# A change to a kernel

A Trainium2 kernel in Tile. Each change is traced through the code before it is run; then its result is given, and at the end why.

## The reference

~~~python
import numpy as np
def setup_inputs():
    B, C, H, W = 8, 64, 256, 256
    return {"x": np.random.randn(B, C, H, W).astype(np.float32)}
def reference(x):
    B, C, H, W = x.shape
    pH, pW = 8, 8
    oH, oW = H // pH, W // pW
    x_r = x.reshape(B, C, oH, pH, oW, pW)
    pooled = x_r.max(axis=(3, 5))
    upsampled = np.repeat(np.repeat(pooled, pH, axis=2), pW, axis=3)
    return (x - upsampled).astype(np.float32)
import numpy as _np_drawn
_drawn = setup_inputs
def setup_inputs():
    _np_drawn.random.seed(95305849)
    return _drawn()
~~~

## The kernel

This version passes the check below.

~~~python
from contextlib import ExitStack
import concourse.bass as bass
import concourse.tile as tile
from concourse import bass_utils, mybir
from concourse._compat import with_exitstack
F32 = mybir.dt.float32
ROW = 2048
CHUNKS = [2] + [6] * 20 + [2, 2, 1, 1]
@with_exitstack
def kernel_body(
    ctx: ExitStack,
    tc: tile.TileContext,
    x: bass.AP,
    out: bass.AP,
):
    nc = tc.nc
    P = nc.NUM_PARTITIONS
    B, C, H, W = x.shape
    pH = pW = 8
    oW = W // pW
    x_rows = x.rearrange("b c (oh ph) w -> (b c oh) (ph w)", ph=pH)
    out_rows = out.rearrange("b c (oh ph) w -> (b c oh) (ph w)", ph=pH)
    assert sum(CHUNKS) * P == x_rows.shape[0]
    big = max(CHUNKS)
    data = ctx.enter_context(tc.tile_pool(name="data", bufs=4))
    small = ctx.enter_context(tc.tile_pool(name="small", bufs=4))
    at = 0
    for R in CHUNKS:
        src = x_rows[at : at + P * R].rearrange("(p r) d -> p (r d)", r=R)
        dst = out_rows[at : at + P * R].rearrange("(p r) d -> p (r d)", r=R)
        at += P * R
        dat = data.tile([P, big * ROW], F32, name="dat")[:, : R * ROW]
        pooled = small.tile([P, big * oW], F32, name="pooled")[:, : R * oW]
        nc.sync.dma_start(out=dat, in_=src)
        wins = dat.rearrange("p (r ph ow pw) -> p r ph ow pw", r=R, ph=pH, ow=oW)
        tops = pooled.rearrange("p (r ow) -> p r ow", r=R)
        if R == 1:
            nc.vector.tensor_reduce(
                out=tops[:, 0],
                in_=wins[:, 0].rearrange("p ph ow pw -> p ow ph pw"),
                axis=mybir.AxisListType.XY,
                op=mybir.AluOpType.max,
            )
        else:
            nc.vector.tensor_reduce(
                out=tops,
                in_=wins.rearrange("p r ph ow pw -> p r ow ph pw"),
                axis=mybir.AxisListType.XY,
                op=mybir.AluOpType.max,
            )
        for r in range(R):
            nc.vector.tensor_tensor(
                out=wins[:, r],
                in0=wins[:, r],
                in1=tops[:, r].unsqueeze(1).unsqueeze(3).to_broadcast([P, pH, oW, pW]),
                op=mybir.AluOpType.subtract,
            )
        nc.scalar.dma_start(out=dst, in_=dat)
_INS = ['x']
_OUTS = [((8, 64, 256, 256), 'float32')]
def kernel(**inputs):
    import numpy as _np
    import concourse.bacc as _bacc
    import concourse.tile as _tile
    from concourse import mybir as _mybir
    from concourse.bass_utils import run_bass_kernel_spmd as _run
    nc = _bacc.Bacc("TRN2", target_bir_lowering=False, num_devices=1)
    arrays, args = {}, []
    for name in _INS:
        a = _np.ascontiguousarray(inputs[name])
        if a.dtype.kind in "iu":
            a = a.astype(_np.int64)
        arrays[f"in_{name}_dram"] = a
        args.append(nc.dram_tensor(f"in_{name}_dram", a.shape, _mybir.dt.from_np(a.dtype), kind="ExternalInput").ap())
    for i, (shape, dtype) in enumerate(_OUTS):
        dt = _mybir.dt.from_np(_np.dtype(dtype))
        args.append(nc.dram_tensor(f"out_{i}_dram", shape, dt, kind="ExternalOutput").ap())
    with _tile.TileContext(nc) as tc:
        kernel_body(tc, *args)
    r = _run(nc, [arrays], core_ids=[0])
    got = tuple(r.results[0][f"out_{i}_dram"] for i in range(len(_OUTS)))
    return got[0]
~~~

## The check

Each version is built for the chip and then run in the instruction-level simulator with its race detector on. The run must end, and the outputs must be finite and agree with the reference within bounds. A version can fail by a data race, a semaphore race, a deadlock, NaN or inf, wrong values, a read of memory that it has not written, or a refusal by the build. The simulator fills memory that was never written with NaN and refuses most reads of bytes that still belong to an earlier tile. Tile gives a tile its slot at its first write; tiles of one tag take their slots in the order in which the code first writes them, while other ready work may be reordered; a deadlock over slots is found when the kernel is built.

## Change 1, to the kernel above

~~~diff
--- before.py
+++ after.py
@@ -5,7 +5,11 @@
 from concourse._compat import with_exitstack
 F32 = mybir.dt.float32
 ROW = 2048
-CHUNKS = [2] + [6] * 20 + [2, 2, 1, 1]
+HEAD = [[2, 2]]
+SIZE = 4
+ROUNDS = 5
+TAIL = [2, 1, 1]
+SLOTS = 6
 @with_exitstack
 def kernel_body(
     ctx: ExitStack,
@@ -18,44 +22,100 @@
     B, C, H, W = x.shape
     pH = pW = 8
     oW = W // pW
+    HEADS = len(HEAD)
     x_rows = x.rearrange("b c (oh ph) w -> (b c oh) (ph w)", ph=pH)
     out_rows = out.rearrange("b c (oh ph) w -> (b c oh) (ph w)", ph=pH)
-    assert sum(CHUNKS) * P == x_rows.shape[0]
-    big = max(CHUNKS)
-    data = ctx.enter_context(tc.tile_pool(name="data", bufs=4))
-    small = ctx.enter_context(tc.tile_pool(name="small", bufs=4))
-    at = 0
-    for R in CHUNKS:
-        src = x_rows[at : at + P * R].rearrange("(p r) d -> p (r d)", r=R)
-        dst = out_rows[at : at + P * R].rearrange("(p r) d -> p (r d)", r=R)
-        at += P * R
-        dat = data.tile([P, big * ROW], F32, name="dat")[:, : R * ROW]
-        pooled = small.tile([P, big * oW], F32, name="pooled")[:, : R * oW]
-        nc.sync.dma_start(out=dat, in_=src)
-        wins = dat.rearrange("p (r ph ow pw) -> p r ph ow pw", r=R, ph=pH, ow=oW)
-        tops = pooled.rearrange("p (r ow) -> p r ow", r=R)
-        if R == 1:
-            nc.vector.tensor_reduce(
-                out=tops[:, 0],
-                in_=wins[:, 0].rearrange("p ph ow pw -> p ow ph pw"),
-                axis=mybir.AxisListType.XY,
-                op=mybir.AluOpType.max,
-            )
-        else:
-            nc.vector.tensor_reduce(
-                out=tops,
-                in_=wins.rearrange("p r ph ow pw -> p r ow ph pw"),
-                axis=mybir.AxisListType.XY,
-                op=mybir.AluOpType.max,
-            )
+    sizes = [sum(h) for h in HEAD] + [SIZE] * (ROUNDS * SLOTS) + [sum(TAIL)]
+    assert sum(sizes) * P == x_rows.shape[0] and max(sizes) == SIZE
+    starts = [P * sum(sizes[:i]) for i in range(len(sizes))]
+    data = ctx.enter_context(tc.tile_pool(name="data", bufs=1))
+    dats = [data.tile([P, SIZE * ROW], F32, name=f"dat{i}") for i in range(SLOTS)]
+    tops = [data.tile([P, SIZE * oW], F32, name=f"tops{i}") for i in range(SLOTS)]
+    pieces = sum(len(h) for h in HEAD)
+    first = [tc.alloc_semaphore(f"first{i}") for i in range(pieces)]
+    loaded = [tc.alloc_semaphore(f"loaded{i}") for i in range(SLOTS)]
+    stored = [tc.alloc_semaphore(f"stored{i}") for i in range(SLOTS)]
+    reduced = tc.alloc_semaphore("reduced")
+    ready = tc.alloc_semaphore("ready")
+    def dram(rows, i):
+        n = sizes[i]
+        return rows[starts[i] : starts[i] + P * n].rearrange("(p r) d -> p (r d)", r=n)
+    def cuts(parts):
+        lo = 0
+        for R in parts:
+            yield lo, R
+            lo += R
+    def pool_and_subtract(slot, lo, R, wait, taken):
+        part = dats[slot][:, lo * ROW : (lo + R) * ROW]
+        wins = part.rearrange("p (r ph ow pw) -> p r ph ow pw", r=R, ph=pH, ow=oW)
+        maxs = tops[slot][:, lo * oW : (lo + R) * oW].rearrange("p (r ow) -> p r ow", r=R)
+        if wait is not None:
+            nc.vector.wait_ge(wait, 16)
+        nc.vector.tensor_reduce(
+            out=maxs if R > 1 else maxs[:, 0],
+            in_=(
+                wins.rearrange("p r ph ow pw -> p r ow ph pw")
+                if R > 1
+                else wins[:, 0].rearrange("p ph ow pw -> p ow ph pw")
+            ),
+            axis=mybir.AxisListType.XY,
+            op=mybir.AluOpType.max,
+        ).then_inc(reduced, 1)
+        nc.vector.wait_ge(reduced, 1)
         for r in range(R):
-            nc.vector.tensor_tensor(
+            sub = nc.vector.tensor_tensor(
                 out=wins[:, r],
                 in0=wins[:, r],
-                in1=tops[:, r].unsqueeze(1).unsqueeze(3).to_broadcast([P, pH, oW, pW]),
+                in1=maxs[:, r].unsqueeze(1).unsqueeze(3).to_broadcast([P, pH, oW, pW]),
                 op=mybir.AluOpType.subtract,
             )
-        nc.scalar.dma_start(out=dst, in_=dat)
+            if r == 0 and R > 1:
+                sub.then_inc(reduced, -1)
+            elif r == 1 and r < R - 1 and taken is not None:
+                sub.then_inc(taken, -16)
+        sub.then_inc(ready, 1)
+        if R == 1:
+            nc.vector.sem_inc(reduced, -1)
+    last = len(sizes) - 1
+    with tc.tile_critical(no_gpsimd_drain=True):
+        landed = [0] * SLOTS
+        k = 0
+        for i in range(len(sizes)):
+            slot = i % SLOTS
+            if landed[slot]:
+                nc.sync.wait_ge(stored[slot], 16 * landed[slot])
+            parts = HEAD[i] if i < HEADS else [sizes[i]]
+            for lo, R in cuts(parts):
+                part = slice(lo * ROW, (lo + R) * ROW)
+                nc.sync.dma_start(out=dats[slot][:, part], in_=dram(x_rows, i)[:, part]).then_inc(
+                    first[k] if i < HEADS else loaded[slot], 16
+                )
+                k += 1
+            landed[slot] += len(TAIL) if i == last else len(parts)
+        done = 0
+        for i in range(len(sizes)):
+            slot = i % SLOTS
+            for lo, R in cuts(HEAD[i] if i < HEADS else TAIL if i == last else [SIZE]):
+                part = slice(lo * ROW, (lo + R) * ROW)
+                done += 1
+                nc.scalar.wait_ge(ready, done)
+                nc.scalar.dma_start(
+                    out=dram(out_rows, i)[:, part], in_=dats[slot][:, part]
+                ).then_inc(stored[slot], 16)
+        k = 0
+        for i in range(HEADS):
+            for lo, R in cuts(HEAD[i]):
+                pool_and_subtract(i, lo, R, first[k], None)
+                k += 1
+        with nc.vector.Fori(0, ROUNDS):
+            for j in range(SLOTS):
+                slot = (HEADS + j) % SLOTS
+                pool_and_subtract(slot, 0, SIZE, loaded[slot], loaded[slot])
+        for lo, R in cuts(TAIL):
+            pool_and_subtract(last % SLOTS, lo, R, loaded[last % SLOTS] if lo == 0 else None, None)
+        for n in range(SLOTS):
+            slot = (last + 1 + n) % SLOTS
+            nc.sync.wait_ge(stored[slot], 16 * landed[slot])
 _INS = ['x']
 _OUTS = [((8, 64, 256, 256), 'float32')]
 def kernel(**inputs):
~~~

### Trace

1. The hunks, in order.
- Constants: `CHUNKS` gives way to `HEAD = [[2, 2]]`, `SIZE = 4`, `ROUNDS = 5`, `TAIL = [2, 1, 1]`, `SLOTS = 6`.
- Setup: `sizes`, `starts`; one pool with `bufs=1` holds six `dat{i}` and six `tops{i}`; semaphores `first0`, `first1`, `loaded0..5`, `stored0..5`, `reduced`, `ready`.
- Helpers `dram` and `cuts` form DRAM views and pieces.
- `pool_and_subtract`: reduce, then subtracts on VectorE, with hand-written waits, increments and decrements.
- A `tile_critical` block: loads on sync, stores on scalar, compute on vector with a `Fori` loop, final waits on `stored`.

2. Shapes and space. `sizes` = [4] + [4]×30 + [4]: 32 chunks, sum 128; 128×128 = 16384 = 8×64×32 rows, so the assert holds. Each `dat` tile is 4×2048×4 B = 32 KiB; six give 192 KiB. Each `tops` is 4×32×4 = 512 B; six give 3 KiB. Total 195 KiB, well under the roughly 208 KiB usable. The names differ, so each tile has its own tag and slot.

3. Indices. `dram(rows, i)` is [128, 4×2048]; `part` slices the same columns in DRAM and SBUF, so a piece with `lo = 2, R = 2` covers rows 2 and 3 of every partition on both sides. Chunk i uses slot i % 6. The loop's j-th body uses slot (1+j) % 6: round 0 covers chunks 1..6 as slots 1,2,3,4,5,0, and round 4 ends on chunk 30, slot 0. `last` = 31, slot 1. `tops` is written by the reduce before the subtracts read it, and every output row is stored once.

4. Slot reuse, `stored`. Chunk 0 has two parts, so `landed[0]` = 2. Chunk 6 waits `stored[0] >= 32`, both head stores. Chunk 12 waits 48, chunk 30 waits 96, the final wait is 112. Slot 1: chunk 7 waits 16, chunk 31 waits 80, then `landed[1]` = 8 and the final wait is 128 over five stores plus three tail stores. Can a later store fill an earlier count? A later store of a slot needs the load that sits behind that very wait, so each wait value is the full total of the stores that can exist. Closed by `nc.sync.wait_ge(stored[slot], 16 * landed[slot])`.

5. `first`. Each head load has its own semaphore; `k` restarts at 0 for the vector part; waits of 16 match `first0` and `first1`. No sharing.

6. `loaded`. Chunk 1: the load adds 16, vector waits 16, subtract r = 1 carries `then_inc(taken, -16)` since 1 < 3. Can the next load's increment come before the decrement? The load of chunk 7 waits on `stored[1]`, whose store waits on `ready`, raised by subtract r = 3 at completion. The Trainium skill, page "PSUM — Partial Sum Buffer", states that the VectorE queue is strict FIFO and that engine-attached updates fire at completion. The decrement thus precedes the reload through the chain `ready`, `stored`. Can the next wait on the same semaphore see the old 16? It comes six chunks later, behind five waits on other semaphores and five rounds of `reduced`, each met by a later reduce's completion. The value there is 0 until the new load lands. Slot 0 first uses `loaded0` at chunk 6, from 0. Chunk 31 waits once at `lo == 0` and leaves 16; the later tail pieces follow in the same queue behind that wait.

7. `ready`. One increment per piece: 2 + 30 + 3 = 35; scalar waits `done` = 1..35 in the same piece order. It only climbs, from one engine. For R = 2 the last subtract is r = 1, the `elif` is false, so it carries only `ready`. For R = 1, r = 0 carries only `ready`. No instruction gets two updates. Does `ready` on the last subtract cover the earlier ones? They ran before it in the same FIFO pipe, and the store reads after its completion.

8. `reduced`, R > 1. Head piece 0: reduce makes it 1, `wait_ge(reduced, 1)` passes, subtract r = 0 returns it to 0 at its completion, subtract r = 1 follows. Piece 1: wait `first1`, reduce, `wait_ge(reduced, 1)`. Can this second wait be met by the stale 1 of piece 0? No wait lies between the decrement and this wait that observes subtract r = 0 finished: `first1` is raised by a DMA alone. The Trainium skill, page "VectorE: DVE Perf Modes", says a held instruction waits for earlier ones only on a change of quadrant, which is absent here, but also that the next op, if held, does not start until the pipe drains, and that one intervening op removes a stale read. Between the decrement and the next use stand subtract r = 1 and the next reduce. If the wait gates the following subtract at the head of the engine queue, the decrement has fired two instructions earlier and only the new reduce meets it. If the detector demands a semaphore edge for same-engine order, the decrement is unordered with the wait. The placing of the decrement on r = 0 leaves at least two instructions of margin everywhere with R > 1, including across the loop's back edge.

9. `reduced`, R = 1, the last two tail pieces. Piece `lo = 2`: reduce to 1, wait, subtract with `ready`, then `nc.vector.sem_inc(reduced, -1)`. This is a sequencer update, which does not wait for completion of earlier work. It does follow `wait_ge(reduced, 1)` in the same stream. As a wait of its own, that blocks the sequencer until the value is 1; the decrement then gives 0 before the reduce of piece `lo = 3` is even issued, and the last wait sees only that reduce. If instead the wait were folded onto the subtract and evaluated in the engine queue, the decrement could run ahead of it, and the wait would be missed. How the builder lowers `wait_ge` and `sem_inc` is not among the printed lines. As printed, the order is wait, subtract, decrement, reduce, wait, and it is sound. A negative amount on `sem_inc` is also a builder matter; the Trainium skill does not say.

10. Same-engine hazards. The reduce of a later chunk overwrites `tops[slot]` read six chunks earlier, with completed `reduced` rounds between. Head and tail pieces use disjoint columns of `dats` and `tops`. Both inputs of each subtract start at partition 0, so the quadrant hang does not apply. All operands are SBUF, fp32; the `Fori` body uses static addresses only.

11. Deadlock? Loads 0..5 are free; load i waits on store i−6, which waits on compute i−6, which waits on load i−6. The chain runs backwards only. The final waits match the counts of step 4, so the output lands before the block ends.

12. Weighing. Space, indices and counts agree, and no fault is certain. The riskiest access is the up-and-down semaphore `reduced`, whose decrement is ordered with the next wait only by vector program order; it is closed by `nc.vector.wait_ge(reduced, 1)` standing before each decrement and by the instructions between the decrement and the next wait. A semaphore race there is the likeliest failure if one comes. The forecast is a pass, with moderate confidence.

Verdict before the run: it passes the check (chance of passing: 57 in 100).

### Result

The version failed with a semaphore race.

~~~text
SemaphoreRace: DVE (I-208) waits for semaphore $114 reduced >= 1 but is not ordered after DVE (I-204) (decremented it to 0), which can make it false again: on hardware the wait may pass before that, after it, or never.
~~~

## Trying a fix

The message says that I-208 waits for `reduced` >= 1 without being ordered after the decrement on I-204. The distance fits the two head pieces, likely with I-204 as subtract r = 0 of the first: then come subtract r = 1, the wait on `first1`, the reduce, and `nc.vector.wait_ge(reduced, 1)` as I-208. `first1` is raised by a DMA, so nothing there observes I-204 finished, and the old 1 can satisfy I-208. Step 8 saw this, but let queue distance stand for order. `sub.then_inc(reduced, -1)` sets it off, in every piece with R > 1, the loop included. A repair must put the decrement before the next wait in the waiting sequencer's own stream. Directly after `wait_ge` suits all piece sizes and replaces the R = 1 form.

~~~diff
--- before.py
+++ after.py
@@ -63,4 +63,5 @@
         ).then_inc(reduced, 1)
         nc.vector.wait_ge(reduced, 1)
+        nc.vector.sem_inc(reduced, -1)
         for r in range(R):
             sub = nc.vector.tensor_tensor(
@@ -70,11 +71,7 @@
                 op=mybir.AluOpType.subtract,
             )
-            if r == 0 and R > 1:
-                sub.then_inc(reduced, -1)
-            elif r == 1 and r < R - 1 and taken is not None:
+            if r == 1 and r < R - 1 and taken is not None:
                 sub.then_inc(taken, -16)
         sub.then_inc(ready, 1)
-        if R == 1:
-            nc.vector.sem_inc(reduced, -1)
     last = len(sizes) - 1
     with tc.tile_critical(no_gpsimd_drain=True):
~~~

Each piece now runs reduce, wait, decrement, subtracts. The sequencer takes the 1 away after its wait and before it issues the next reduce, so each wait counts exactly one reduce and `reduced` is 0 at every loop edge. Counts of `ready`, `stored` and space stay. The risk is `loaded`, still lowered on subtract r = 1: its next wait rests on later reduces having been observed, which should order it. A lowering of `sem_inc` outside the sequencer would also fail. Chance of passing: 77 in 100.

The patched version passed the check.

The run confirms that lowering `reduced` behind its own wait removes the race; the patched version was not run on a chip. It cures the fault and gives up no overlap of loads or stores. "A repair must put the decrement" in the sequencer's stream is too strong: waiting for the subtract's completion would also order it. The `taken` decrement passed where it stands; no hunk ran alone.

## Why change 1 failed

A wait must be ordered either before or after any decrement that can make it false. I-208 comes later in program order than I-204, but nothing ordered it after that decrement. The Trainium skill, page "PSUM — Partial Sum Buffer", says sequencer instructions wait for dispatch of earlier work, not completion. The original kernel was protected by the semaphores that Tile generated. A chip is exposed too: the VectorE page calls a same-engine read-after-write unsafe without a semaphore. No run showed stale values.

The trace in hindsight. Step 8 closed on "at least two instructions of margin", assuming that the wait is evaluated at the head of the engine queue. The drain and intervening-op remarks that it cites concern engine ops and data, not semaphore waits. Step 9 itself treats the wait as blocking the sequencer, which contradicts step 8.

Step 9's "it is sound" is false in the failing version: the wait at `lo = 2` can meet the stale 1 of piece `lo = 0`. Its reading of `sem_inc` as a sequencer update behind the wait agrees with the patched version, which uses that order for every piece.

Step 6's "each met by a later reduce's completion" and step 10's "with completed `reduced` rounds between" rest on the same error. The patched version makes those rounds real. Step 3's "`tops` is written by the reduce before the subtracts read it" is also not assured in the failing version, because a wait met by the stale 1 lets a subtract start before its reduce has finished. Step 12's closing line orders the decrement only after the earlier wait, not before the next one. The counts of steps 2, 4 and 7 hold.

To carry over. Where a change reuses a semaphore by decrementing it, check that every wait which the decrement can make false is ordered before the decrement or after it has taken effect. For a decrement carried by a compute instruction, program order on the same engine does not put a later standalone wait after it, and neither do instructions in between, unless one of them waits for the completion of that instruction or of a later compute instruction on the engine. A decrement that the sequencer makes behind its own wait is ordered with the waits that follow in the same stream.
